# A change to a kernel

A Trainium2 kernel in raw Bass. Each change is traced through the code before it is run; then its result is given, and at the end why.

## The inputs

From the reference program:

~~~python
D_MODEL = 1024
BATCH = 1
SEQ = 512
DEPTH = 2
GRID_W = 64
CTX_LEN = 256
F32 = jnp.float32
EPS = 1e-6
NEG = -1e30
N_MOD = 9
FFN_RESIDUAL = 0.5
D_FF = 256 * math.ceil(8 * D_MODEL / 3 / 256)
HEAD_DIM = 64
A_Q_HEADS = D_MODEL // (2 * HEAD_DIM)
A_KV_HEADS = max(1, A_Q_HEADS // 4)
WINDOW = 128
BLOCK = 128
ROPE_BASE = 10000.0
R_DIM = 64
R_HEADS = D_MODEL // (2 * R_DIM)
R_CHUNK = 128
R_MIN_EXP = 5.0
A_Q_W = A_Q_HEADS * HEAD_DIM
A_KV_W = A_KV_HEADS * HEAD_DIM
R_W = R_HEADS * R_DIM
Q_WIDTHS = (A_Q_W, R_W, R_W)
KV_WIDTHS = (A_KV_W, A_KV_W, R_W, R_W)
Q_SIDE = sum(Q_WIDTHS)
IN_W = Q_SIDE + sum(KV_WIDTHS)
MIX_W = A_Q_W + R_W
HY_EMB = 33
HY_ORDER = 64
HY_SHORT = 3
HY_MAX_DECAY = math.log(1e-2) / 0.3
HY_MIN_DECAY = math.log(1e-2) / 1.5
N_EVEN = (DEPTH + 1) // 2
N_ODD = DEPTH // 2
kernel_name = 'hybrid_swa_retention_hyena_prefix_dit'
_drawn_inputs = setup_inputs
def setup_inputs(seed: int = 0) -> dict:
    key = jax.random.key(seed)
    ks = iter(jax.random.split(key, 32))
    D = D_MODEL
    def nrm(shape, s):
        return jax.random.normal(next(ks), shape, F32) * s
    expo = jnp.arange(R_HEADS, dtype=F32) + R_MIN_EXP
    decay0 = jnp.log(2.0 ** expo - 1.0)
    return {
        'x': nrm((BATCH, SEQ, D), 1.0),
        'c': nrm((BATCH, D), 1.0),
        'ctx': nrm((BATCH, CTX_LEN, D), 1.0),
        'c_ctx': nrm((D,), 1.0),
        'w_mod': nrm((DEPTH, D, N_MOD * D), 0.5 * D ** -0.5),
        'b_mod': nrm((DEPTH, N_MOD * D), 0.02),
        'norm_pre': 1.0 + nrm((DEPTH, 3, D), 0.02),
        'norm_post': 1.0 + nrm((DEPTH, 3, D), 0.02),
        'ffn_gate': nrm((DEPTH, 2, D, D_FF), D ** -0.5),
        'ffn_up': nrm((DEPTH, 2, D, D_FF), D ** -0.5),
        'ffn_down': nrm((DEPTH, 2, D_FF, D), D_FF ** -0.5),
        'mix_w_in': nrm((N_EVEN, D, IN_W), D ** -0.5),
        'attn_sink': nrm((N_EVEN, A_Q_HEADS), 0.5),
        'ret_decay': decay0 + nrm((N_EVEN, 2, R_HEADS), 0.1),
        'mix_w_out': nrm((N_EVEN, MIX_W, D), MIX_W ** -0.5),
        'hy_w_in': nrm((N_ODD, D, 3 * D), D ** -0.5),
        'hy_b_in': nrm((N_ODD, 3 * D), 0.02),
        'hy_short_w': nrm((N_ODD, HY_SHORT, 3 * D), HY_SHORT ** -0.5),
        'hy_short_b': nrm((N_ODD, 3 * D), 0.02),
        'hy_f0': nrm((N_ODD, HY_EMB, HY_ORDER), HY_EMB ** -0.5),
        'hy_fb0': nrm((N_ODD, HY_ORDER), 0.1),
        'hy_f1': nrm((N_ODD, HY_ORDER, HY_ORDER), HY_ORDER ** -0.5),
        'hy_fb1': nrm((N_ODD, HY_ORDER), 0.1),
        'hy_f2': nrm((N_ODD, HY_ORDER, HY_ORDER), HY_ORDER ** -0.5),
        'hy_fb2': nrm((N_ODD, HY_ORDER), 0.1),
        'hy_f3': nrm((N_ODD, HY_ORDER, 2 * D), 0.05 * HY_ORDER ** -0.5),
        'hy_freq': 1.0 + nrm((N_ODD, HY_ORDER), 0.02),
        'hy_bias': nrm((N_ODD, D), 1.0),
        'hy_w_out': nrm((N_ODD, D, D), D ** -0.5),
    }
def setup_inputs(seed=0):
    import zlib
    import numpy as np
    out = dict(_drawn_inputs(seed))
    spreads = {}
    factors = {'norm_pre': 3.172,
     'norm_post': 5.307,
     'attn_sink': 64.0,
     'hy_b_in': 6.024,
     'hy_short_b': 5.597,
     'hy_fb0': 4.56,
     'hy_fb1': 4.791,
     'hy_fb2': 2.941,
     'hy_freq': 8.0}
    for name, (base, spread) in spreads.items():
        noise = np.random.default_rng([zlib.crc32(name.encode()), seed]).standard_normal(out[name].shape)
        drawn = base * np.exp(spread * noise) if base else spread * noise
        out[name] = jnp.asarray(drawn.astype(out[name].dtype))
    for name, factor in factors.items():
        out[name] = (out[name] * factor).astype(out[name].dtype)
    return out
~~~

## The kernel

This version passes the check below. Parts that the changes do not touch are left out, as marked.

~~~python
from contextlib import ExitStack
import math
import numpy as np
import concourse.bass as bass
from concourse import mybir
F32 = mybir.dt.float32
F32R = mybir.dt.float32r
ALU = mybir.AluOpType
ACT = mybir.ActivationFunctionType
AX = mybir.AxisListType
P = 128
D = 1024
KT = D // P
SEQ = 512
# ... lines 15 to 24 left out
RING = 4
# ... lines 26 to 30 left out
HB = 256
# ... lines 32 to 45 left out
FIRST_CTX = ORDER.index(RK[0])
# ... lines 47 to 52 left out
def items_of(s):
    return range(min(ITEMS + LAG, ITEMS * s // ITEM_STEPS), min(ITEMS + LAG, ITEMS * (s + 1) // ITEM_STEPS))
def step_of(item):
    return next(s for s in range(2 * UNITS) if item in items_of(s))
PAIR_END = [step_of(KEY_TILES * (t + 1) - 1 + LAG) for t in range(HEADS // 2)]
# ... lines 58 to 63 stand in the diff
    lo, hi = max(n - 1, 0), min(n + 2, SEQ // P)
    return h, n, lo, hi, (hi - lo) * P + CTX
def stepped(eng, n, body, unrolled=False):
    body(0, False)
    if unrolled:
        for i in range(1, n - 1):
            body(i, False)
    elif n > 2:
        with eng.Fori(1, n - 1) as i:
# ... lines 73 to 77 left out
        self.first = 0
# ... lines 79 to 82 left out
    def __init__(self, first, layer, v, steps, who=0, other=None):
        self.first, self.layer, self.v, self.steps, self.who, self.other = first, layer, v, steps, who, other or {}
# ... lines 85 to 89 left out
def build(nc, io):
# ... lines 91 to 93 left out
        s.first = stages[-1][1].first + stages[-1][1].blocks if stages else 0
# ... lines 95 to 97 left out
    for which, half0, down0 in [(0, Mods(2, 0, 2, 6), Mods(8, 0, 2, 4, 1, {3: (8, 0)})), (0, None, None)]:
# ... lines 99 to 106 left out
    for which, (half0, half1, down0) in [(1, (None, Mods(12, 1, 0, 5), None)), (2, (None, None, Mods(17, 1, 5, 4)))]:
# ... lines 108 to 111 left out
    hy_in = stage("hy_in", io["hy_in"], 24, 1024)
    hy_out = stage("hy_out", io["hy_out"], KT, 1024)
# ... lines 114 to 123 left out
    with ExitStack() as ctx:
        def sb(name, shape, dt=F32):
            return ctx.enter_context(nc.sbuf_tensor(name, shape, dt))
        def sem(name):
            return ctx.enter_context(nc.semaphore(name))
# ... lines 129 to 136 left out
        with ExitStack() as r:
            h_hi = r.enter_context(nc.sbuf_tensor("h_hi", [P, KT, SEQ], F32R))
            h_lo = r.enter_context(nc.sbuf_tensor("h_lo", [P, KT, SEQ], F32R))
        filt = sb("filt", [P, 3, 4, 512])
        term = sb("term", [P, 2, 1024])
# ... lines 142 to 145 left out
        spare_hi = sb("spare_hi", [P, RING, 1024])
        with ExitStack() as r:
            w_lo = r.enter_context(nc.sbuf_tensor("w_lo", [P, RING, 1024], F32R))
        spare_lo = sb("spare_lo", [P, RING, 1024])
# ... lines 150 to 162 left out
        square = sb("square", [P, 2, SEQ])
# ... lines 164 to 177 left out
        filt_dram = nc.dram_tensor("filt_dram", (2, P, 3, 4, 512), F32).ap()
# ... lines 179 to 184 left out
        def rb(name, shape, dt=F32):
            return scopes[-1].enter_context(nc.sbuf_tensor(name, shape, dt))
# ... lines 187 to 230 left out
            taps = [taps0, taps1]
        with region():
            x0 = rb("x0", [P, KT, SEQ])
            u_t = rb("u_t", [P, KT, SEQ])
# ... lines 235 to 249 stand in the diff
        ctx_wide = mod_row[:].rearrange("p (t c) -> p t c", t=2)
        raw_landed = [sem(f"raw_landed{i}") for i in range(RING)]
        hi_split, lo_split, block_done, result_read = map(sem, ("hi_split", "lo_split", "block_done", "result_read"))
        silu_ready, act_hi_ready, act_ready = map(sem, ("silu_ready", "act_hi_ready", "act_ready"))
        mod_landed = [sem(f"mod_landed{i}") for i in range(RING)]
        mod_used, mod_row_ready, mod_turned, mod_ready, mod_summed = map(
            sem, ("mod_used", "mod_row_ready", "mod_turned", "mod_ready", "mod_summed"))
        loaded, zeroed, c_ready = sem("loaded"), sem("zeroed"), sem("c_ready")
        c_loaded, x_loaded, ctx_loaded = sem("c_loaded"), sem("x_loaded"), sem("ctx_loaded")
        square_ready, square_used = sem("square_ready"), sem("square_used")
        stat_ready, rms_ready, rinv_ready, wide_ready, rbc_ready = map(
            sem, ("stat_ready", "rms_ready", "rinv_ready", "wide_ready", "rbc_ready"))
        norm_ready, full_ready, h_hi_ready, h_ready, x_ready = map(
            sem, ("norm_ready", "full_ready", "h_hi_ready", "h_ready", "x_ready"))
        stored = sem("stored")
        gain_ready, gain_sums, gained_ready, gain_summed = map(sem, ("gain_ready", "gain_sums", "gained_ready", "gain_summed"))
        ms_kept, rinv2_ready = sem("ms_kept"), sem("rinv2_ready")
        ms_ready, rms2_ready, wide2_ready, rbc2_ready = map(sem, ("ms_ready", "rms2_ready", "wide2_ready", "rbc2_ready"))
        GAIN_OPS, GAIN_STAT, RBC2 = 20, 6, 7
        wide2 = full[:, 1, :].rearrange("p (t c) -> p t c", t=4)
        def gain_buffers(s):
            if s.cols == 1024:
                b = [spare_post[:, n, :] for n in range(5)]
            else:
                b = [term[:, 0, 0:SEQ], term[:, 0, SEQ:2 * SEQ], term[:, 1, 0:SEQ], term[:, 1, SEQ:2 * SEQ], filt[:, 2, 3, :]]
            return b[0], b[1], b[2], b[3:5]
        rope_landed, rot_landed = sem("rope_landed"), sem("rot_landed")
        side_loaded, padded, dve_step = sem("side_loaded"), sem("padded"), sem("dve_step")
        z_copied, rot_ready, roped = sem("z_copied"), sem("rot_ready"), sem("roped")
        v_copied, v_turned, v_ready, gate_ready = sem("v_copied"), sem("v_turned"), sem("v_ready"), sem("gate_ready")
        scores_ready, scores_read, exp_ready, probs_ready = map(sem, ("scores_ready", "scores_read", "exp_ready", "probs_ready"))
        probs_turned, probs_t_ready, pv_done = map(sem, ("probs_turned", "probs_t_ready", "pv_done"))
        att_hi_ready, att_out_ready, ret_hi_ready, ret_out_ready = map(
            sem, ("att_hi_ready", "att_out_ready", "ret_hi_ready", "ret_out_ready"))
        ls_in, ls_exp = sem("ls_in"), sem("ls_exp")
        arg_ready, decay_exp = sem("arg_ready"), sem("decay_exp")
        ret_scores, att_ready, ret_done = sem("ret_scores"), sem("att_ready"), sem("ret_done")
        table_ready, rsum_ready = sem("table_ready"), sem("rsum_ready")
        weighed = [square[:, 0, :], square[:, 1, :], sumsq[:, :], idle_hi[:, G_W:G_W + SEQ]]
        silu_g = term[:].rearrange("p a (b c) -> p (a b) c", c=SEQ)
        hid_landed, hid_sum, hid_arg, hid_ready = map(sem, ("hid_landed", "hid_sum", "hid_arg", "hid_ready"))
        f3_landed, dft_landed, taps_sum, taps_ready = map(sem, ("f3_landed", "dft_landed", "taps_sum", "taps_ready"))
        taper_landed = [sem(f"taper_landed{i}") for i in range(4)]
        part_sum, odd_ready, filt_ready = map(sem, ("part_sum", "odd_ready", "filt_ready"))
# ... lines 294 to 300 stand in the diff
        def products(eng, step_sem, step, c, i, part, t0, t1, done, before):
            def flat(v):
# ... lines 303 to 309 stand in the diff
            out = flat(y_f[c][:, i, 2 * part:2 * part + 2, :])
            terms = [out, t0, t1, t0]
            made = [0] * 4
            if before:
# ... lines 314 to 319 stand in the diff
            def add(n, last=False):
                nonlocal step
                eng.wait_ge(step_sem, step if n > 1 else made[n])
                ins = eng.tensor_tensor(out, out, terms[n], pairs[n][2])
                ins.then_inc(done if last else step_sem, 1)
                step += 0 if last else 1
            make(0)
            make(1)
            make(2)
            add(1)
            eng.wait_ge(step_sem, step)
            make(3)
            add(2)
            add(3, last=True)
            return step
# ... lines 335 to 337 left out
        def _(sp):
# ... lines 339 to 351 left out
            def load_block(b, rel, first, src):
                slot = (first + rel) % RING
                sp.wait_ge(lo_split, b + 1)
                sp.dma_start(raw[:, slot, 0:src.shape[-1]], src).then_inc(raw_landed[slot], 16)
            def store_filter():
                for n in range(6):
                    c, d = divmod(n, 3)
                    sp.wait_ge(filt_ready, 2 * n + 2)
                    sp.dma_start(filt_dram[c][:, d], made[:, d]).then_inc(filt_stored[d], 16)
# ... lines 361 to 381 left out
            sp.wait_ge(yf_ready, 8)
# ... lines 383 to 390 left out
        def _(pe):
            at = {"p": 0, "f": 0, "norm": 0, "h": 0, "fused": 0}
            pending = None
            pe.sem_inc(block_done, RING)
# ... lines 395 to 462 left out
            def gate_up(s, T, beside=lambda i: None, paired_done=lambda: None):
# ... lines 464 to 467 left out
                def step(i, last):
                    paired = isinstance(i, int) and i == 0
                    if paired:
                        for j in range(together):
                            pe.wait_ge(lo_split, RING + b0 + j + 1)
                            pe.wait_ge(result_read, p0 + j + 1)
                        for k, j in side_by_side(together):
# ... lines 475 to 478 left out
                            if k == KT - 1:
                                ins.then_inc(block_done, 1)
# ... lines 481 to 639 left out
            def mixer_in():
# ... lines 641 to 662 left out
                for n, tile in enumerate(ORDER):
                    b = mix_in.first + n
                    pe.wait_ge(lo_split, RING + b + 1)
# ... lines 666 to 673 left out
                    ins.then_inc(block_done, 1)
# ... lines 675 to 681 left out
            def attention_retention():
# ... lines 683 to 693 left out
                def turn(u):
                    w = window(u)[4] // P
                    pe.wait_ge(probs_ready, u + 1)
                    if u:
                        pe.wait_ge(probs_t_ready, u)
                    for t in range(w):
                        ins = pe.transpose(psum[:, 2 + t // 4, t % 4 * P:t % 4 * P + P], probs[:, u % 2, t * P:t * P + P],
                                           ident[:, :])
                    ins.then_inc(probs_turned, 1)
# ... lines 703 to 750 left out
            def project(s, ready):
                for d in range(s.blocks):
                    b = s.first + d
                    pe.wait_ge(lo_split, RING + b + 1)
                    pe.wait_ge(result_read, at["p"] + 1)
                    for k in range(KT):
# ... lines 757 to 760 left out
                        ins = three(psum[:, at["p"] % 4, :], (b % RING, k * P), P, h_hi[:, k, :], h_lo[:, k, :],
                                    k == 0, k == KT - 1)
                    ins.then_inc(block_done, 1)
# ... lines 764 to 770 left out
            def hyena():
                at["h"] += KT
                def turn(d):
                    pe.wait_ge(u_t_ready, d + 1)
                    if d >= 2:
                        pe.wait_ge(u_ready, d - 1)
                    for t in range(4):
                        ins = pe.transpose(psum[:, 6 + d % 2, t * P:t * P + P], u_t[:, d, t * P:t * P + P], ident[:, :])
                    ins.then_inc(u_turned, 1)
                for n in range(4):
                    pe.wait_ge(lo_split, RING + hy_in.first + n + 1)
                    pe.wait_ge(result_read, at["p"] + n + 1)
                for k, n in side_by_side(4):
                    if n == 0:
                        pe.wait_ge(h_ready, at["h"] - KT + k + 1)
                    ins = three(psum[:, (at["p"] + n) % 4, :], ((hy_in.first + n) % RING, k * P), P, h_hi[:, k, :], h_lo[:, k, :],
                                k == 0, k == KT - 1)
# ... lines 788 to 794 stand in the diff
                    pe.wait_ge(result_read, at["p"] + 1)
                    for k in range(KT):
                        ins = three(psum[:, at["p"] % 4, :], (b % RING, k * P), P, h_hi[:, k, :], h_lo[:, k, :],
# ... lines 798 to 831 stand in the diff
        @block.scalar
        def _(act):
            at = {"p": 0, "f": 0, "norm": 0, "xr": 0, "pre": 0, "stat": 0, "fused": 0}
            def split_hi(b0, i, cols):
                slot = b0 % RING
                act.wait_ge(raw_landed[slot], 16 * (i + b0 // RING + 1))
                act.wait_ge(block_done, b0 + 4 * i + 1)
                act.activation(w_hi[:, slot, 0:cols], raw[:, slot, 0:cols], ACT.Copy).then_inc(hi_split, 1)
# ... lines 840 to 847 left out
            def copy_odd(n):
# ... lines 849 to 851 left out
                act.activation(odd_part[:, n % 4, :], psum[:, 2 * (n % 2) + 1, :], ACT.Copy).then_inc(odd_ready, 1)
            def gate_up(s, T, beside=lambda i, j: None):
                b0, p0, f0 = s.first, at["p"], at["f"]
                def step(i, last):
                    for j in range(2):
# ... lines 857 to 862 left out
                        act.wait_ge(block_done, RING + b0 + 4 * i + 2 * j + 1)
                        act.activation(silu[:, j, 0:T], psum[:, bank, 0:T], ACT.Silu).then_inc(silu_ready, 1)
                        act.wait_ge(result_read, BANKS + p0 + 4 * i + 2 * j + 2)
                        act.activation(act_hi[:, bass.ds(2 * i + j, 1), 0:T], prod[:, j:j + 1, 0:T],
                                       ACT.Copy).then_inc(act_hi_ready, 1)
# ... lines 868 to 909 left out
            def square_x(src, T, base, tiles=range(KT)):
                n0 = KT * at["norm"]
                for d in tiles:
# ... lines 913 to 916 left out
                    act.activation(square[:, d % 2, 0:T], src[:, d, 0:T], ACT.Square).then_inc(square_ready, 1)
# ... lines 918 to 932 left out
            def adaln_tile(T, layer, i, who, hi, d):
# ... lines 934 to 941 left out
                act.activation(hi[:, d, 0:T], full[:, d % 2, 0:T], ACT.Copy).then_inc(h_hi_ready, 1)
            def first_ffns():
# ... lines 944 to 950 left out
                def ctx_in(i, dd):
                    if i == 0 and dd == 0:
                        act.wait_ge(block_done, RING + sx[3].first)
# ... lines 954 to 967 left out
                def x_in(i, dd):
                    if i == 0 and dd == 0:
                        act.wait_ge(block_done, RING + sc[3].first)
# ... lines 971 to 1009 left out
            for d in range(3):
                act.wait_ge(filt_stored[d], 32)
# ... lines 1012 to 1015 left out
            def mixer_in():
# ... lines 1017 to 1023 left out
                def ctx_in(tiles):
                    for d in tiles:
# ... lines 1026 to 1029 left out
                        act.activation(hc_hi[:, d, :], y[:, d, CTX:SEQ], ACT.Copy).then_inc(h_hi_ready, 1)
# ... lines 1031 to 1039 left out
                def turned():
                    nonlocal values
                    act.wait_ge(v_turned, values + 1)
                    dst = rv[:, :, values * P:values * P + P] if values < len(RV) else av
                    act.activation(dst[:, 0:4, :], psum[:, 6, :].rearrange("p (t c) -> p t c", t=4), ACT.Copy)
                    act.activation(dst[:, 4:6, :], psum[:, 7, 0:CTX].rearrange("p (t c) -> p t c", t=2),
                                   ACT.Copy).then_inc(v_ready, 1)
                    values += 1
                for n, tile in enumerate(ORDER):
# ... lines 1049 to 1055 left out
                    if tile in ROTATED:
                        act.wait_ge(block_done, RING + b + 1)
                        if rotated >= 2:
                            act.wait_ge(rot_ready, rotated - 1)
                        act.activation(full[:, rotated % 2, :], psum[:, p % 4, :], ACT.Copy).then_inc(z_copied, 1)
# ... lines 1061 to 1067 left out
                act.wait_ge(block_done, RING + mix_in.first + IN_TILES)
                act.activation(silu_g, rg[:], ACT.Silu).then_inc(gate_ready, 1)
            def attention_retention():
# ... lines 1071 to 1077 left out
                def normalize(u):
                    w, i = window(u)[4], u % 2
                    act.wait_ge(rsum_ready, u + 1)
                    act.activation(probs[:, i, 0:w], probs[:, i, 0:w], ACT.Copy, scale=stats[:, i, 5:6]).then_inc(probs_ready, 1)
                def copy_out(u):
# ... lines 1083 to 1086 left out
                    flat = psum[:, 2:4, :].rearrange("p b c -> p (b c)")
                    act.activation(probs_t[:, u % 4, 0:w], flat[:, 0:w], ACT.Copy).then_inc(probs_t_ready, 1)
                def att_out(t):
                    act.wait_ge(pv_done, 8 * t + 8)
                    act.activation(h_hi[:, t, :], psum[:, 4, :], ACT.Copy).then_inc(att_hi_ready, 1)
# ... lines 1092 to 1111 left out
                def ret_out(t):
                    act.wait_ge(oval_ready, t + 1)
                    act.activation(h_hi[:, 4 + t, :], full[:, 0, :], ACT.Copy).then_inc(ret_hi_ready, 1)
                act.wait_ge(side_loaded, 32)
# ... lines 1116 to 1118 left out
                for s in range(MIX_STEPS):
# ... lines 1120 to 1129 left out
                    if s in TABLE_AT[:-1]:
                        for a in range(2):
                            table(2 * TABLE_AT.index(s) + 2 + a)
                    if s in PAIR_END:
                        squares(PAIR_END.index(s))
                    if s - INVERTED - 2 in PAIR_END:
                        ret_out(PAIR_END.index(s - INVERTED - 2))
            def project(s, gain):
                n0, p0 = KT * at["norm"], at["p"]
                warm_root()
                for d in range(KT):
# ... lines 1141 to 1145 left out
                    act.activation(square[:, d % 2, :], y[:, d, :], ACT.Square).then_inc(square_ready, 1)
# ... lines 1147 to 1154 left out
            def hyena():
                adaln_in(SEQ, 1, 1, 0, h_hi)
                act.wait_ge(side_loaded, 16 * 6)
                act.wait_ge(padded, 2)
                def turned(d):
# ... lines 1160 to 1172 stand in the diff
                        act.wait_ge(conv_done, n - 1)
                    act.activation(zp[:, n % 2, 1:SEQ + 1], psum[:, at["p"] % 4, :], ACT.Identity,
                                   bias=hy_cols[:, 0, col:col + 1]).then_inc(z_ready, 1)
                    at["p"] += 1
                    act.wait_ge(z_ready, n + 1)
                    if kind == 0 and d:
                        act.wait_ge(u_t_ready, d)
# ... lines 1180 to 1201 stand in the diff
            fused_norm(hy_out)
            ffn(ffns[4], SEQ, 1, 2, 0)
        @block.vector
        def _(dve):
            at = {"p": 0, "f": 0, "norm": 0, "xr": 0, "pre": 0, "step": 0, "z": 3, "fused": 0}
# ... lines 1207 to 1210 left out
            dve.sem_inc(lo_split, RING)
            dve.sem_inc(result_read, BANKS)
            def split_lo(b0, i, cols):
                slot = b0 % RING
                dve.wait_ge(hi_split, b0 + 4 * i + 1)
                ins = dve.tensor_tensor(w_lo[:, slot, 0:cols], raw[:, slot, 0:cols], w_hi[:, slot, 0:cols].bitcast(F32),
                                        ALU.subtract)
                ins.then_inc(lo_split, 1)
            def ahead(s, i, rel, last):
# ... lines 1220 to 1222 left out
                split_lo(s.first + rel, i, cols)
# ... lines 1224 to 1226 left out
            def mod_finish(g, layer, v):
                dve.wait_ge(mod_turned, g + 1)
                turned = psum[:, MODT, 0:256].rearrange("p (h j c) -> p c j h", h=2, j=4)
                for who in range(2):
                    dst = mod[:, layer, bass.ds(v, 1), who, :].rearrange("p o (j h) -> p (o j) h", h=2)
                    bias = b_mod[:, layer, bass.ds(v, 1), :].rearrange("p o (j h) -> p (o j) h", h=2)
                    ins = dve.tensor_tensor(dst, turned[:, who], bias, ALU.add)
# ... lines 1234 to 1272 left out
            def make_part(n):
# ... lines 1274 to 1276 left out
                if c:
                    dve.wait_ge(filt_stored[d], 16)
# ... lines 1279 to 1285 left out
            def gain_pre(layer, i):
# ... lines 1287 to 1290 left out
                ins.then_inc(dve_step, 1)
            def gain_post(layer, i, w):
# ... lines 1293 to 1296 left out
                ins.then_inc(dve_step, 1)
# ... lines 1298 to 1313 left out
            def gate_up(s, T, beside=lambda i, j: None):
                nonlocal pending
                b0, p0, f0 = s.first, at["p"], at["f"]
                def step(i, last):
                    for j in range(2):
# ... lines 1319 to 1324 left out
                        dve.wait_ge(block_done, RING + b0 + 4 * i + 2 * j + 2)
# ... lines 1326 to 1339 left out
            def add_square(n, T, d):
                dve.wait_ge(square_ready, n + 1)
                dve.wait_ge(square_used, n)
                if d == 0:
                    dve.tensor_copy(sumsq[:, 0:T], square[:, 0, 0:T]).then_inc(square_used, 1)
                    return
                dve.tensor_tensor(sumsq[:, 0:T], sumsq[:, 0:T], square[:, d % 2, 0:T], ALU.add).then_inc(square_used, 1)
# ... lines 1347 to 1569 left out
            def seq(ins):
                ins.then_inc(dve_step, 1)
                at["step"] += 1
                dve.wait_ge(dve_step, at["step"])
# ... lines 1574 to 1627 left out
            def mixer_in():
# ... lines 1629 to 1680 left out
                for n, tile in enumerate(ORDER):
# ... lines 1682 to 1685 left out
                    dve.wait_ge(block_done, RING + b + 1)
# ... lines 1687 to 1722 left out
            def attention_retention():
                dve.wait_ge(side_loaded, 32)
# ... lines 1725 to 1765 left out
                def invert(t, part):
                    dve.wait_ge(orms_ready, t + 1)
                    part = slice(part * P, part * P + P)
                    dve.reciprocal(full[:, 0, part], full[:, 1, part]).then_inc(dve_step, 1)
                    at["step"] += 1
                def finish(t):
                    dve.wait_ge(dve_step, at["step"])
# ... lines 1773 to 1781 left out
                for s in range(MIX_STEPS):
# ... lines 1783 to 1788 left out
                    if s - INVERTED - 3 in PAIR_END:
                        ret_out(PAIR_END.index(s - INVERTED - 3))
# ... lines 1791 to 1793 left out
                    for part in range(4):
                        if s - 2 - part in PAIR_END:
                            invert(PAIR_END.index(s - 2 - part), part)
                    if s - 2 - INVERTED in PAIR_END:
                        finish(PAIR_END.index(s - 2 - INVERTED))
            def project(s, gain):
                n0, b0 = KT * at["norm"], s.first
                seq(dve.memset(sumsq[:, :], 0.0))
                for d in range(KT):
                    split_ahead(b0 + d)
                    if d == KT - 1:
                        split_lo(s.following.first + 2, 0, 1024)
                    dve.wait_ge(block_done, RING + b0 + d + 1)
# ... lines 1807 to 1809 left out
                    if d < KT - 1:
                        dve.wait_ge(square_ready, n0 + d + 1)
                        dve.wait_ge(square_used, n0 + d)
                        dve.tensor_tensor(sumsq[:, :], sumsq[:, :], square[:, d % 2, :], ALU.add).then_inc(square_used, 1)
# ... lines 1814 to 1819 left out
            mixer_in()
            attention_retention()
            dve.wait_ge(ms_kept, 1)
            mixer_out(mix_out, 0)
# ... lines 1824 to 1836 stand in the diff
                    dve.scalar_tensor_tensor(dst, zp[:, n % 2, 0:SEQ], hy_cols[:, 1, col:col + 1], dst, ALU.mult, ALU.add).then_inc(result_read, 1)
                    at["p"] += 1
                    dve.wait_ge(result_read, BANKS + at["p"])
                    dve.scalar_tensor_tensor(dst, zp[:, n % 2, 2:SEQ + 2], hy_cols[:, 3, col:col + 1], dst, ALU.mult, ALU.add).then_inc(conv_done, 1)
                    if kind == 1:
                        dve.wait_ge(conv_done, n + 1)
                        dve.tensor_tensor(u_t[:, d, :], short[:, 0, :], short[:, 1, :], ALU.mult).then_inc(u_t_ready, 1)
                def gate(n):
# ... lines 1845 to 1870 stand in the diff
        @block.gpsimd
        def _(pool):
            def load_mod(g, layer, v):
                for k in range(KT):
# ... lines 1875 to 1882 left out
            pool.wait_ge(block_done, RING + mix_in.first)
# ... lines 1884 to 1890 left out
            pool.wait_ge(block_done, RING + mix_in.first + ORDER.index(AK[-1]) + 1)
            pool.dma_start(mask[:], io["mask"]).then_inc(side_loaded, 16)
            pool.dma_start(dist[:], io["dist"]).then_inc(side_loaded, 16)
# ... lines 1894 to 1908 left out
            pool.wait_ge(block_done, RING + hy_in.first)
            pool.wait_ge(x_ready, 40)
            pool.dma_start(hy_cols[:, 0, :], io["hy_b_in"]).then_inc(side_loaded, 16)
            pool.dma_start(hy_cols[:, 1:4, :], io["hy_short_w"]).then_inc(side_loaded, 16)
# ... lines 1913 to 1929 stand in the diff
    t["ident"] = np.eye(P, dtype=np.float32)
    half = HEAD // 2
    rot = np.zeros((P, P), np.float32)
    for m in range(P):
# ... lines 1934 to 1948 left out
    for n, ang in enumerate((ang_a, ang_r)):
# ... lines 1950 to 1961 left out
    at = np.abs(lag)
# ... lines 1963 to 1982 left out
    t["dft"] = np.ascontiguousarray(fwd.reshape(2, P, 4, P).transpose(1, 0, 2, 3)).astype(np.float32)
    back = np.concatenate([np.cos(n * th).T, -np.sin(n * th).T], 0) / HB
    t["idft"] = np.ascontiguousarray(back.reshape(4, P, HB).transpose(1, 0, 2)).astype(np.float32)
# ... lines 1986 to 1990 left out
def tiles(w):
    K, M = w.shape
    return w.reshape(K // P, P, M // P, P).transpose(2, 1, 0, 3).reshape(M // P, P, K)
def columns(v):
    return np.moveaxis(v.reshape(v.shape[:-1] + (v.shape[-1] // P, P)), -1, 0)
def layout(inp):
# ... lines 1997 to 2006 left out
    for l in range(2):
        for j in range(2):
            pair = np.stack([tiles(a["ffn_gate"][l, j]), tiles(a["ffn_up"][l, j])], 1)
            gu.append(pair.reshape(2 * FT, P, D))
            down = a["ffn_down"][l, j].reshape(FT, P, KT, P).transpose(2, 1, 0, 3)
            n = HALF_TILES[0]
            for out, part, per in ((da, down[:, :, :n], n // 2), (db, down[:, :, n:], (FT - n) // 2)):
                out.append(part.reshape(KT, P, 2, per, P).transpose(0, 2, 1, 3, 4).reshape(2 * KT, P, per * P))
# ... lines 2015 to 2021 stand in the diff
    o["hy_b_in"] = columns(a["hy_b_in"][0])
    o["hy_short_w"] = columns(a["hy_short_w"][0])
    o["hy_short_b"] = columns(a["hy_short_b"][0])
    o["hy_bias"] = columns(a["hy_bias"][0])
    o["hy_f"] = np.zeros((P, 3, P), np.float32)
    for half in range(2):
        at = HID * half
        for n, f in enumerate((a["hy_f0"][0], a["hy_f1"][0], a["hy_f2"][0])):
# ... lines 2030 to 2034 left out
def kernel(**inputs):
# ... lines 2036 to 2039 left out
    io = {k: nc.dram_tensor(f"in_{k}", v.shape, mybir.dt.from_np(v.dtype), kind="ExternalInput").ap()
          for k, v in arrays.items()}
    io["out"] = nc.dram_tensor("out", (P, KT, SEQ), F32, kind="ExternalOutput").ap()
# ... lines 2043 to 2046 left out
~~~

## The check

Each version is built for the chip and then run in the instruction-level simulator with its race detector on. The run must end, and the outputs must be finite and agree with the reference within bounds. A version can fail by a data race, a semaphore race, a deadlock, NaN or inf, wrong values, a read of memory that it has not written, or a refusal by the build. The simulator fills memory that was never written with NaN and refuses most reads of bytes that still belong to an earlier tile.

## Change 1, to the kernel above

~~~diff
--- before.py
+++ after.py
@@ -58,6 +58,11 @@
 TABLE_AT = [step_of(KEY_TILES * t + 4) for t in range(HEADS // 2)]
 INVERTED = 3
 MIX_STEPS = PAIR_END[-1] + INVERTED + 4
+TURN_AT = [5, 6, 7, 8, 10, 12, 14, 16]
+FORWARD_AT = 17
+CONV_PARTS = ((0, 0), (0, 1), (1, 0), (1, 1))
+def hy_block(n):
+    return divmod(n, 2) if n < 16 else (n - 16, 2)
 def window(u):
     t, n, a = u // 8, u // 2 % 4, u % 2
     h = 2 * t + a
@@ -235,15 +240,18 @@
             u = rb("u", [P, 4, D])
             hy_cols = rb("hy_cols", [P, 5, 24])
             hy_bias = rb("hy_bias", [P, KT])
+            zp = rb("zp", [P, 2, SEQ + 2])
+            dft = rb("dft", [P, 2, 4, P])
+            idft = rb("idft", [P, 4, HB])
+            spectrum0 = rb("spectrum0", [P, 2, 4, 512])
             with region():
-                zp = rb("zp", [P, 2, SEQ + 2])
-                short = rb("short", [P, 3, SEQ])
+                short = rb("short", [P, 2, SEQ])
             with region():
-                dft = rb("dft", [P, 2, 4, P])
-                idft = rb("idft", [P, 4, HB])
-                spectra = [rb("spectrum0", [P, 2, 4, 512]), rb("spectrum1", [P, 2, 4, 512])]
+                spectra = [spectrum0, rb("spectrum1", [P, 2, 4, 512])]
                 u_f = [spectra[0], raw[:].rearrange("p b (m c) -> p (b m) c", c=512).rearrange("p (j m) c -> p j m c", j=2)]
                 y_f = [spectra[1], spectra[0]]
+        filters = [[filt[:, d] for d in range(3)],
+                   [v.rearrange("p b (m c) -> p (b m) c", c=512) for v in (spare_hi[:, 0:2], spare_hi[:, 2:4], spare_lo[:, 0:2])]]
         psum = ctx.enter_context(nc.psum_tensor("psum", [P, 8, 512], F32))
         DOWN_BANK, STAT, RBC, MODP, MODT = (4, 3), 4, 5, 6, 7
         CTX_STAT, CTX_RBC = 6, 7
@@ -294,7 +302,8 @@
         odd_part = spare_hi[:, 2:4, :].rearrange("p b (a c) -> p (b a) c", c=512)
         filt_stored = [sem(f"filt_stored{d}") for d in range(3)]
         z_ready, mid_ready, conv_done, u_t_ready = map(sem, ("z_ready", "mid_ready", "conv_done", "u_t_ready"))
-        u_turned, u_ready, filt_loaded = sem("u_turned"), sem("u_ready"), sem("filt_loaded")
+        u_turned, u_ready, filt_loaded = sem("u_turned"), sem("u_ready"), [[sem(f"filt_loaded{c}{d}") for d in range(3)] for c in range(2)]
+        waves_loaded = sem("waves_loaded")
         uf_sum, uf_ready, yf_ready = map(sem, ("uf_sum", "uf_ready", "yf_ready"))
         back_ready, g_ready, g_hi_ready, g_split = map(sem, ("back_ready", "g_ready", "g_hi_ready", "g_split"))
         osq_ready, osum_ready, orms_ready, oval_ready = map(sem, ("osq_ready", "osum_ready", "orms_ready", "oval_ready"))
@@ -303,7 +312,7 @@
                 return v.rearrange("p m c -> p (m c)")
             pairs = []
             for j in range(2):
-                k_re, k_im = flat(filt[:, i - j + 1, 0:2, :]), flat(filt[:, i - j + 1, 2:4, :])
+                k_re, k_im = flat(filters[c][i - j + 1][:, 0:2, :]), flat(filters[c][i - j + 1][:, 2:4, :])
                 u_re, u_im = flat(u_f[c][:, j, 0:2, :]), flat(u_f[c][:, j, 2:4, :])
                 pairs += ([(k_re, u_re, ALU.add), (k_im, u_im, ALU.subtract)] if part == 0 else
                           [(k_re, u_im, ALU.add), (k_im, u_re, ALU.add)])
@@ -314,6 +323,7 @@
                 eng.wait_ge(done, before)
             def make(n):
                 nonlocal step
+                eng.wait_ge(filt_loaded[c][i - n // 2 + 1], 16)
                 eng.tensor_tensor(terms[n], pairs[n][0], pairs[n][1], ALU.mult).then_inc(step_sem, 1)
                 step += 1
                 made[n] = step
@@ -788,7 +798,23 @@
                     if k == KT - 1:
                         ins.then_inc(block_done, 1)
                 at["p"] += 4
-                turn(0)
+                def forward(c, units):
+                    for m in units:
+                        n = 8 * c + m
+                        if n >= 4:
+                            pe.wait_ge(uf_ready, n - 3)
+                        for k in range(2):
+                            ins = pe.matmul(psum[:, 4 + n % 4, :], dft[:, k, m % 4, :],
+                                            u[:, 2 * (m // 4) + k, c * 512:c * 512 + 512], start=(k == 0), stop=(k == 1))
+                        ins.then_inc(uf_sum, 1)
+                def back(c, i, part):
+                    pe.wait_ge(yf_ready, 4 * c + 2 * i + part + 1)
+                    for t in range(4):
+                        for m in range(2 * part, 2 * part + 2):
+                            ins = pe.matmul(psum[:, 4 * c + t, i * HB:i * HB + HB], y_f[c][:, i, m, t * P:t * P + P],
+                                            idft[:, m, :], start=(m == 0), stop=(m == 3))
+                        if i == 1 and part == 1:
+                            ins.then_inc(back_ready, 1)
                 for n in range(4, 24):
                     b = hy_in.first + n
                     pe.wait_ge(lo_split, RING + b + 1)
@@ -798,34 +824,23 @@
                                     k == 0, k == KT - 1)
                     ins.then_inc(block_done, 1)
                     at["p"] += 1
-                    if n % 3 == 0 and n:
-                        turn(n // 3 - 1)
-                turn(7)
-                pe.wait_ge(side_loaded, 16 * 8)
-                pe.wait_ge(u_ready, KT)
+                    if n in TURN_AT:
+                        turn(TURN_AT.index(n))
+                    if n == FORWARD_AT:
+                        pe.wait_ge(waves_loaded, 16 * 2)
+                        pe.wait_ge(u_ready, KT)
+                        forward(0, range(4))
+                    if n == FORWARD_AT + 1:
+                        forward(0, range(4, 8))
+                forward(1, range(8))
                 pe.wait_ge(result_read, at["p"] + BANKS)
-                for c in range(2):
-                    for j in range(2):
-                        for m in range(4):
-                            n = 8 * c + 4 * j + m
-                            if n >= 4:
-                                pe.wait_ge(uf_ready, n - 3)
-                            for k in range(2):
-                                ins = pe.matmul(psum[:, n % 4, :], dft[:, k, m, :], u[:, 2 * j + k, c * 512:c * 512 + 512],
-                                                start=(k == 0), stop=(k == 1))
-                            ins.then_inc(uf_sum, 1)
-                for c in range(2):
-                    pe.wait_ge(yf_ready, 4 * c + 4)
-                    for t in range(4):
-                        n = 4 * c + t
-                        if n >= 2:
-                            pe.wait_ge(g_ready, n - 1)
-                        for i in range(2):
-                            for m in range(4):
-                                ins = pe.matmul(psum[:, 4 + n % 2, i * HB:i * HB + HB], y_f[c][:, i, m, t * P:t * P + P], idft[:, m, :],
-                                                start=(m == 0), stop=(m == 3))
-                        ins.then_inc(back_ready, 1)
+                for i, part in CONV_PARTS:
+                    back(0, i, part)
+                pe.wait_ge(uf_ready, 16)
+                for i, part in CONV_PARTS:
+                    back(1, i, part)
             hyena()
+            pe.wait_ge(g_ready, KT // 2)
             project(hy_out, lambda k: pe.wait_ge(g_split, k + 1))
             fused_norm(hy_out)
             ffn(ffns[4], SEQ)
@@ -1160,13 +1175,17 @@
                     act.wait_ge(u_turned, d + 1)
                     act.activation(u[:, :, d * P:d * P + P], psum[:, 6 + d % 2, :].rearrange("p (t c) -> p t c", t=4),
                                    ACT.Copy).then_inc(u_ready, 1)
+                def spectrum(c, units):
+                    for m in units:
+                        act.wait_ge(uf_sum, 8 * c + m + 1)
+                        act.activation(u_f[c][:, m // 4, m % 4, :], psum[:, 4 + m % 4, :], ACT.Copy).then_inc(uf_ready, 1)
                 for n in range(24):
                     b = hy_in.first + n
                     if n < 2:
                         split_hi(b + 4, 0, 1024)
                     elif 4 <= n < 22:
                         split_ahead(b)
-                    d, kind = divmod(n, 3)
+                    d, kind = hy_block(n)
                     col = (8, 16, 0)[kind] + d
                     act.wait_ge(block_done, RING + b + 1)
                     if n >= 2:
@@ -1180,22 +1199,21 @@
                     dst = x0[:, d, :] if kind == 2 else short[:, kind, :]
                     act.activation(dst, zp[:, n % 2, 1:SEQ + 1], ACT.Identity, bias=hy_cols[:, 4, col:col + 1],
                                    scale=hy_cols[:, 2, col:col + 1]).then_inc(mid_ready, 1)
-                    if n % 3 == 1 and n > 3:
-                        turned(n // 3 - 1)
-                turned(7)
-                for c in range(2):
-                    if c:
-                        act.wait_ge(lo_split, RING + hy_out.first)
-                    for k in range(8):
-                        act.wait_ge(uf_sum, 8 * c + k + 1)
-                        act.activation(u_f[c][:, k // 4, k % 4, :], psum[:, k % 4, :], ACT.Copy).then_inc(uf_ready, 1)
+                    if n in TURN_AT:
+                        turned(TURN_AT.index(n))
+                    if n == FORWARD_AT:
+                        spectrum(0, range(4))
+                    if n == FORWARD_AT + 1:
+                        spectrum(0, range(4, 8))
+                act.wait_ge(lo_split, RING + hy_out.first)
+                spectrum(1, range(8))
                 for d in range(KT):
                     if d == 4:
                         split_hi(hy_out.first, 0, 1024)
                         split_hi(hy_out.first + 1, 0, 1024)
                     act.wait_ge(g_ready, d + 1)
                     if d == 0:
-                        act.wait_ge(yf_ready, 8)
+                        act.wait_ge(yf_ready, 4)
                     act.activation(h_hi[:, d, :], u_t[:, d, :], ACT.Copy).then_inc(g_hi_ready, 1)
             hyena()
             project(hy_out, gain_out[:, 1, 1, 0, :])
@@ -1824,13 +1842,16 @@
             ffn(ffns[2], SEQ, 0, 2, 0, x, (1, 0))
             ffn(ffns[3], SEQ, 1, 0, 0, x, (1, 1))
             def hyena():
+                def spectra_of(c, i, part):
+                    at["step"] = products(dve, dve_step, at["step"], c, i, part, term[:, 0, :], term[:, 1, :], yf_ready,
+                                          4 * c + 2 * i + part)
                 for n in range(24):
                     b = hy_in.first + n
                     if n < 2:
                         split_lo(b + 4, 0, 1024)
                     elif 4 <= n < 22:
                         split_ahead(b)
-                    d, kind = divmod(n, 3)
+                    d, kind = hy_block(n)
                     col = (8, 16, 0)[kind] + d
                     dst = x0[:, d, :] if kind == 2 else short[:, kind, :]
                     dve.wait_ge(mid_ready, n + 1)
@@ -1845,26 +1866,34 @@
                     dve.wait_ge(back_ready, n + 1)
                     if n >= 2:
                         dve.wait_ge(g_ready, n - 1)
-                    seq(dve.scalar_tensor_tensor(square[:, n % 2, :], u_t[:, n, :], hy_bias[:, n:n + 1], psum[:, 4 + n % 2, :],
+                    seq(dve.scalar_tensor_tensor(square[:, n % 2, :], u_t[:, n, :], hy_bias[:, n:n + 1], psum[:, n, :],
                                                  ALU.mult, ALU.add))
                     dve.tensor_tensor(u_t[:, n, :], square[:, n % 2, :], x0[:, n, :], ALU.mult).then_inc(g_ready, 1)
                 def split_g(tiles):
                     for d in tiles:
                         dve.wait_ge(g_hi_ready, d + 1)
                         dve.tensor_tensor(h_lo[:, d, :], u_t[:, d, :], h_hi[:, d, :].bitcast(F32), ALU.subtract).then_inc(g_split, 1)
-                for c in range(2):
-                    dve.wait_ge(filt_loaded, 16 * (c + 1))
-                    dve.wait_ge(uf_ready, 8 * c + 8)
-                    for n, (i, part) in enumerate(((0, 0), (0, 1), (1, 0), (1, 1))):
-                        at["step"] = products(dve, dve_step, at["step"], c, i, part, term[:, 0, :], term[:, 1, :], yf_ready,
-                                              4 * c + n)
-                    if c:
-                        split_g(range(4))
-                        split_lo(hy_out.first, 0, 1024)
-                        split_lo(hy_out.first + 1, 0, 1024)
-                    for t in range(4):
-                        gate(4 * c + t)
-                split_g(range(4, KT))
+                dve.wait_ge(u_t_ready, KT)
+                dve.wait_ge(uf_ready, 8)
+                for i, part in CONV_PARTS:
+                    spectra_of(0, i, part)
+                dve.wait_ge(uf_ready, 16)
+                for i, part in CONV_PARTS[:3]:
+                    spectra_of(1, i, part)
+                for t in range(4):
+                    gate(t)
+                spectra_of(1, *CONV_PARTS[3])
+                split_g(range(4))
+                gate(4)
+                gate(5)
+                gate(6)
+                split_g((4,))
+                gate(7)
+                split_g((5,))
+                split_lo(hy_out.first, 0, 1024)
+                split_g((6,))
+                split_lo(hy_out.first + 1, 0, 1024)
+                split_g((7,))
             hyena()
             mixer_out(hy_out, 1)
             ffn(ffns[4], SEQ, 1, 2, 0, x)
@@ -1913,17 +1942,13 @@
             pool.dma_start(hy_cols[:, 4, :], io["hy_short_b"]).then_inc(side_loaded, 16)
             pool.dma_start(hy_bias[:, :], io["hy_bias"]).then_inc(side_loaded, 16)
             pool.memset(zp[:], 0.0).then_inc(padded, 1)
-            pool.wait_ge(u_t_ready, KT)
-            pool.wait_ge(conv_done, 24)
-            pool.dma_start(dft[:], io["dft"]).then_inc(side_loaded, 16)
-            pool.dma_start(idft[:], io["idft"]).then_inc(side_loaded, 16)
+            pool.dma_start(dft[:], io["dft"]).then_inc(waves_loaded, 16)
+            pool.dma_start(idft[:], io["idft"]).then_inc(waves_loaded, 16)
+            pool.wait_ge(block_done, RING + hy_in.first + 24)
             for c in range(2):
-                pool.wait_ge(block_done, RING + hy_in.first + 24)
-                if c:
-                    pool.wait_ge(yf_ready, 4)
-                for d in range(3):
+                for d in (1, 0, 2):
                     pool.wait_ge(filt_stored[d], 32)
-                pool.dma_start(filt[:], filt_dram[c]).then_inc(filt_loaded, 16)
+                    pool.dma_start(filters[c][d], filt_dram[c][:, d]).then_inc(filt_loaded[c][d], 16)
     return nc
 def constants():
     t = {}
@@ -2015,7 +2040,7 @@
     o["gate_up"], o["down_a"], o["down_b"] = np.stack(gu), np.stack(da), np.stack(db)
     o["mix_in"] = tiles(a["mix_w_in"][0])[ORDER]
     o["mix_out"] = tiles(a["mix_w_out"][0])
-    o["hy_in"] = tiles(a["hy_w_in"][0])[[t * KT + d for d in range(KT) for t in (1, 2, 0)]]
+    o["hy_in"] = tiles(a["hy_w_in"][0])[[t * KT + d for d, t in ((d, (1, 2, 0)[kind]) for d, kind in map(hy_block, range(24)))]]
     o["hy_out"] = tiles(a["hy_w_out"][0])
     o["sink"] = np.broadcast_to(a["attn_sink"][0][None], (P, HEADS))
     o["ret"] = np.broadcast_to(a["ret_decay"][0].reshape(1, 2 * HEADS), (P, 2 * HEADS))
~~~

### Trace

**Step 1. Hunks in order.**
- Globals: `TURN_AT`, `FORWARD_AT`, `CONV_PARTS`, and `hy_block` (16 blocks of kinds 0/1 in pairs, then 8 of kind 2).
- Buffers: `zp`, `dft`, `idft`, `spectrum0` leave the inner regions. `short` shrinks to 2, and `spectrum1` shares bytes with `short`. `filters[1]` lies in `spare_hi` and `spare_lo`.
- Semaphores: six `filt_loaded`, one `waves_loaded`.
- `products`: reads `filters[c]`, and each `make` waits on its own part.
- PE: turns moved, `forward` on banks 4 to 7, `back` on banks 0 to 7, and a `g_ready` wait before `project`.
- ACT: `spectrum`, new turn places, and `yf_ready` 8 becomes 4.
- DVE: `gate` reads `psum[:, n, :]`, with a new order of products, gates and splits.
- Pool: early `dft`/`idft` loads and six filter loads, with the `conv_done`, `u_t_ready` and `yf_ready` waits gone.
- Host: `hy_in` tile order.

**Step 2. Block order.** n=0 gives (0,0), n=1 (0,1), n=15 (7,1), n=16 (0,2), n=23 (7,2). The host picks `(1, 2, 0)[kind]`, and `col` is `(8, 16, 0)[kind] + d`; the third of the weights and the column agree. `short[:, kind, :]` is indexed with kinds 0 and 1 only, so size 2 is enough. ACT may overwrite `short[0]` at n=2 only after `act.wait_ge(u_t_ready, d)` with d=1, which DVE raises at n=1.

**Step 3. Turns.** `turn(0)` at n=5 needs `u_t_ready` 1 (DVE n=1). `turn(2)` at n=7 needs 3 (DVE n=5) and `u_ready` 1 (ACT n=5). `turn(3)` at n=8 needs 4 (DVE n=7), which needs ACT's `mid_ready` at n=7, issued before `turned(2)`. `turned(2)` needs PE's turn at n=7, which needs DVE n=5 and `u_ready` 1 (ACT n=5). `turn(7)` at n=16 needs DVE n=15. The split for PE block 18 is made by ACT and DVE around n=16, if `split_ahead` reaches two blocks on; the n<2 and n<22 bounds fit that. No cycle appears.

**Step 4. Forward transforms.** At n=17 PE waits `waves_loaded` 32, the full sum of two DMAs, and `u_ready` 8. Banks 6 and 7 are then read out. Banks 4 and 5 served the adaln statistics, whose readers precede the `h_ready` values PE already waited for. Unit 4 (bank 4) waits `uf_ready` 1, unit 8 waits 5, unit 15 (bank 7) waits 12; each is the copy of the same bank's last unit. ACT issues copies 0 to 3 after its n=17 work and 4 to 7 after n=18, which matches PE. `spectrum0` now lies outside the `short` bytes, so writing it early hurts no convolution. `u_f[1]` is `raw`; `act.wait_ge(lo_split, RING + hy_out.first)` stands before it.

**Step 5. Do the filter loads hit live bytes?** `filt` and `term` total 32 KiB, the same as `h_hi` plus `h_lo`, whose scope closed just before them. So `filt` covers `h_hi` and tiles 0 to 3 of `h_lo`, while `term` covers tiles 4 to 7. `spare_lo` covers `w_lo`, and `spare_hi` appears to cover `w_hi`. Pool waits `RING + hy_in.first + 24`, so every matmul reading any of these is complete. Shapes: [P,2,1024] becomes [P,4,512], equal to `filt_dram[c][:, d]`. `make(n)` waits index `i - n // 2 + 1`, the very index `pairs` uses for j = n//2. `term` is written only after such a wait.

**Step 6. Who overwrites the filters?** ACT writes `h_hi[0]` after `yf_ready` 4, when all c=0 reads are complete. For c=1, DVE runs gates 0 to 3 before the last product, so ACT can reach `d == 4` and `split_hi(hy_out.first, ...)` while DVE still reads `filters[1]`. Does this race? `split_hi` waits `raw_landed`, and SP has `sp.wait_ge(yf_ready, 8)`. The `hy_out` loads after it are left out, but `raw` as `u_f[1]` already required that order. `yf_ready` 8 means the last c=1 product is complete, so the chain through SP orders the write. DVE's own `split_lo` comes later still.

**Step 7. Spectra.** `y_f[0]` is `spectrum1`, on `short`'s bytes. `dve.wait_ge(u_t_ready, KT)` completes all `short` reads. `y_f[1]` is `spectrum0`, last read by c=0 products; the c=1 call has before=4 and waits for `yf_ready` 4. PE's `back(0)` reads `spectrum1` meanwhile, a different buffer. The `before` values run 0 to 7 in order, so scratch reuse is waited for.

**Step 8. Inverse accumulation.** Bank t: (0,0) does m=0,1 on columns 0:256, (0,1) does m=2,3, and then (1,0) starts on 256:512. The start flag clears the bits of the whole bank on its quadrants, as the Trainium skill states on its PSUM page. The i=0 sum has already had m=3, so only bits of a finished group are lost and the data stays. `back_ready` rises once per t at (1,1), giving 4c+t+1, what `gate(n)` expects. Banks 0 to 3 are free after `result_read` 24+, and banks 4 to 7 after `uf_ready` 16.

**Step 9. Cycles at the end.** `gate(3)` needs `back_ready` 4. PE issues all of `back(0)` before its `uf_ready` 16 wait, and it needs `yf_ready` 4 only. `back(1,1,1)` needs 8, given after gate 3. `split_g(range(4))` needs `g_hi_ready` 4. `split_g((4,))` needs ACT past its two `split_hi`, which need SP after `yf_ready` 8, already raised. `project` reuses banks 0 to 3 after `g_ready` 4, and its later banks 4 to 7 follow the `g_split` waits.

**Step 10. Removed `conv_done` 24 wait.** Who orders DVE's write of `x0[7]` with `gate(7)`'s read? ACT at n=23 waits only for `conv_done` 22. Between the write and the read DVE executes many products and gates, each with a `dve_step` wait on a later DVE instruction. The Trainium skill's VectorE page calls that queue strict FIFO and says one intervening DVE op or a semaphore removes the stale read. Data is safe; a detector demanding `conv_done` itself would be a residual risk. `zp` no longer shares bytes with `dft`, so that removed wait has no other duty.

**Step 11. Early `dft` load.** It follows `block_done` for all earlier stages and `x_ready` 40, the same gates as `hy_cols` and the `zp` fill. `side_loaded` now ends at 16*6, which ACT waits for; its printed wait for 8 is removed.

**Step 12. Space.** Inner part before: max(4112+6144, 8192+32768) = 40960 bytes. After: 4112+8192+16384+16384 = 45072, so growth is 4112 bytes. The total cannot be formed, because several buffers are left out; this stays a risk. Six added semaphores leave the printed list below the 256 on the core, of which some are reserved.

**Step 13. Weighing.** No printed line shows a fault. The riskiest new access is `filters[1]` in the weight buffers, closed by `sp.wait_ge(yf_ready, 8)` ahead of `raw_landed` in `split_hi`. Space and the unprinted conv ordering hold what doubt remains; the forecast is a pass.

Verdict before the run: it passes the check (chance of passing: 77 in 100).

### Result

The version passed the check.

## Why change 1 passed

A near version failed with a data race:

~~~text
RaceCondition: Single-core race (core 0)
WRITE(filt) without proper synchronization with prior op READ(h_lo) which is PE instruction #8231, but this WRITE is only synchronized with PE instructions through #8220. The current op is SDMA packets on SWDGE queue 0 (qPoolDynamic) engines 0,1,2,3,4,5,6,7,8,9,10,11,12,13,14,15 (#180 on engine 0).
Prior Instruction I-9059 :  PE Matmult out=[dt.float32@psum_set+1536:[[4096, 128], [1, 512]]] in=[dt.float32r@h_lo_set:[[4096, 128], [1, 512]], dt.float32r@w_hi_set+1024:[[4096, 128], [1, 128]]] start_tensor_calc=False stop_tensor_calc=False tile_size=(128, 128) tile_position=(0, 0) 
[cut]
~~~

From that version to this one (the hunks that bear on the fault; 6 others are left out):

~~~diff
--- before.py
+++ after.py
@@ -1861,10 +1863,4 @@
                         dve.wait_ge(conv_done, n + 1)
                         dve.tensor_tensor(u_t[:, d, :], short[:, 0, :], short[:, 1, :], ALU.mult).then_inc(u_t_ready, 1)
-                    if n == PRODUCTS_AT[0]:
-                        dve.wait_ge(filt_loaded, 16)
-                        dve.wait_ge(uf_ready, 8)
-                        dve.wait_ge(u_t_ready, KT)
-                    if n in PRODUCTS_AT:
-                        spectra_of(0, *CONV_PARTS[PRODUCTS_AT.index(n)])
                 def gate(n):
                     dve.wait_ge(back_ready, n + 1)
@@ -1946,10 +1945,9 @@
             pool.dma_start(dft[:], io["dft"]).then_inc(waves_loaded, 16)
             pool.dma_start(idft[:], io["idft"]).then_inc(waves_loaded, 16)
-            for d in range(3):
-                pool.wait_ge(filt_stored[d], 32)
-            pool.dma_start(filt[:], filt_dram[0]).then_inc(filt_loaded, 16)
             pool.wait_ge(block_done, RING + hy_in.first + 24)
-            for d in range(3):
-                pool.dma_start(filters[1][d], filt_dram[1][:, d]).then_inc(filt_loaded, 16)
+            for c in range(2):
+                for d in (1, 0, 2):
+                    pool.wait_ge(filt_stored[d], 32)
+                    pool.dma_start(filters[c][d], filt_dram[c][:, d]).then_inc(filt_loaded[c][d], 16)
     return nc
 def constants():
~~~

The weakest place is the filter load. `filt` and `term` take 24 and 8 KiB per partition, the 32 KiB of `h_hi` and `h_lo`, and `hy_in` matmuls read both operands through block 23. Pool therefore issues `pool.wait_ge(block_done, RING + hy_in.first + 24)` before the loop over `c`, so neither `filters[0]` nor `filters[1]` is written while PE still reads those bytes or the weight buffers. DVE writes `term` only after `eng.wait_ge(filt_loaded[c][i - n // 2 + 1], 16)`, which inherits that order.

The near version issued `pool.dma_start(filt[:], filt_dram[0])` above the `RING + hy_in.first + 24` wait, behind `filt_stored` and the earlier Pool waits for `RING + hy_in.first` and `x_ready` 40, none of which covers the `hy_in` matmuls. The message names that pair: a write of `filt` on the SWDGE queue against PE's read of `h_lo`, instruction #8231, with PE ordered only through #8220. Its products at the blocks in `PRODUCTS_AT`, whose values are not printed, would also have written `term`, over `h_lo` tiles 4 to 7, inside the block loop; the message does not reach that, so it is likely, not run.

The deciding rule, from the message and the code's overlay: a DMA write needs a wait covering the last PE read of the same bytes. Filter order on the chip is not run.

The trace in hindsight. Step 5 decided it: it found the byte overlay and the `+ 24` wait that covers it. The near version printed the same wait, but below its `filt` load.

Step 9 is loose where it says of `project` "its later banks 4 to 7": the printed matmul writes `psum[:, at["p"] % 4, :]`, banks 0 to 3, which `pe.wait_ge(g_ready, KT // 2)`, value 4, frees. Step 10 names the wrong page for the strict FIFO: the Trainium skill states it on its TensorE and PSUM pages, while the VectorE page gives the remedy of a semaphore or one intervening DVE op.

Steps 3, 5 and 6 rested partly on left-out lines: the reach of `split_ahead`, the place of `w_hi`, and SP's `hy_out` loads after `yf_ready` 8. The pass settles the space doubt of step 12 (growth 45072 - 40960 = 4112 bytes) and the detector doubt of step 10. It does not settle the second for the chip.

To carry over. When a load is moved earlier into a buffer that shares bytes with matmul operands, add up the overlay in bytes and check that the issuing queue waits for the last matmul reading them, and that scratch beside it inherits that wait.
